# A change to a kernel

A Trainium2 kernel in Tile. Each change is traced through the code before it is run; then its result is given, and at the end why.

## The inputs

From the reference program:

~~~python
D_MODEL = 2048
BATCH = 1
SEQ = 256
DEPTH = 1
DEC_BATCH = 8
DEC_SEQ = 8
PAST_LEN = 2048
PAGE_SIZE = 128
W_A = D_MODEL // 4
N_HEADS_A = 4
CONV_K = 31
W_B = D_MODEL // 4
N_HEADS_B = 4
HEAD_B = W_B // N_HEADS_B
CHUNK = 128
W_C = D_MODEL // 2
SSM_GROUP = 16
N_GROUPS_C = W_C // SSM_GROUP
SSM_STATE = 64
W_MIX = W_A + W_B + W_C
D_IN = 2 * W_A + 2 * W_B + W_C
D_FF = -(-(8 * D_MODEL) // (3 * 256)) * 256
EPS = 1e-6
LOG_DT_MIN = -6.907755
LOG_DT_MAX = -2.302585
kernel_name = "hymba_conv_gmlp_s5_decode_step"
_first_inputs = setup_inputs
_narrow_inputs = setup_inputs
~~~

The reference program's inputs, by name, type and shape:

~~~text
x_prompt: float32 [1, 256, 2048]
x_sample: float32 [8, 8, 2048]
state_conv: float32 [1, 8, 30, 512]
state_ssm_re: float32 [1, 8, 64, 64]
state_ssm_im: float32 [1, 8, 64, 64]
g_mix: float32 [1, 2048]
w_in: float32 [1, 2048, 3072]
conv_w: float32 [1, 31, 512]
conv_b: float32 [1, 512]
ln_a_g: float32 [1, 512]
ln_a_b: float32 [1, 512]
ln_v_g: float32 [1, 512]
ln_v_b: float32 [1, 512]
w_s: float32 [1, 4, 128, 128]
b_s: float32 [1, 4, 128]
a_re: float32 [1, 64, 64]
a_im: float32 [1, 64, 64]
log_dt: float32 [1, 64]
b_re: float32 [1, 64, 64, 16]
b_im: float32 [1, 64, 64, 16]
c_re: float32 [1, 64, 16, 64]
c_im: float32 [1, 64, 16, 64]
d_skip: float32 [1, 64, 16]
w_glu: float32 [1, 64, 16, 32]
b_glu: float32 [1, 64, 32]
w_out: float32 [1, 2048, 2048]
g_ffn: float32 [1, 2048]
w_gu: float32 [1, 2048, 11264]
w_down: float32 [1, 5632, 2048]
g_final: float32 [2048]
~~~

## The kernel

This version passes the check below. Parts that the changes do not touch are left out, as marked.

~~~python
import math
from contextlib import ExitStack
import concourse.bass as bass
import concourse.tile as tile
from concourse import mybir
from concourse.masks import make_identity
F32 = mybir.dt.float32
F32R = mybir.dt.float32r
I32 = mybir.dt.int32
AF = mybir.ActivationFunctionType
ALU = mybir.AluOpType
PSUM = bass.MemoryType.PSUM
NT = 320
NP = 256
KC = 16
EPS = 1e-6
MAGIC = 12582912.0
MULT, ADD, SUB = ALU.mult, ALU.add, ALU.subtract
# ... lines 19 to 25 stand in the diff
        ctx.enter_context(tc.manual_schedule())
        _build(ctx, nc, tc, I, O)
class Vec:
    def __init__(self, v):
        self.v, self.t = v, 0.0
    def _add(self, out, fixed, per):
# ... lines 32 to 38 stand in the diff
    def scalar_tensor_tensor(self, out, a, s, b, op0, op1):
        self._add(out, 0.129, 0.00104)
        return self.v.scalar_tensor_tensor(out, a, s, b, op0=op0, op1=op1)
    def tensor_scalar(self, out, a, s1, s2, op0, op1=None):
        self._add(out, 0.129, 0.0006)
        if op1 is None:
            return self.v.tensor_scalar(out, a, s1, s2, op0=op0)
        return self.v.tensor_scalar(out, a, s1, s2, op0=op0, op1=op1)
    def tensor_copy(self, out, a):
        self._add(out, 0.068, 0.00104)
        return self.v.tensor_copy(out, a)
# ... lines 50 to 58 left out
class Later:
    def __init__(self, v):
        self.v, self.ops = v, []
    def __getattr__(self, name):
        return lambda *a, **k: self.ops.append(lambda: getattr(self.v, name)(*a, **k))
class Wait:
    def __init__(self, n):
        self.n = n
# ... lines 67 to 69 left out
class Side:
    def __init__(self, vec):
        self.vec, self.live, self.now, self.pe = vec, [], 0, 0.0
# ... lines 73 to 75 left out
        self.live.sort(key=lambda x: x.prio)
# ... lines 77 to 87 left out
    def run(self):
# ... lines 89 to 93 left out
        while self.vec.t <= self.pe:
# ... lines 95 to 105 left out
    def until(self, cond):
        while not cond():
# ... lines 108 to 113 left out
def _build(ctx, nc, tc, I, O):
    A, G, T = nc.scalar, nc.gpsimd, nc.tensor
    V = Vec(nc.vector)
    side = Side(V)
    wp = ctx.enter_context(tc.tile_pool(name="w", bufs=3))
    ap4 = ctx.enter_context(tc.tile_pool(name="a4", bufs=12))
    kp = ctx.enter_context(tc.tile_pool(name="k", bufs=1))
    dp = ctx.enter_context(tc.tile_pool(name="d", bufs=2, space=bass.MemoryType.DRAM))
    pacc = ctx.enter_context(tc.tile_pool(name="pacc", bufs=3, space=PSUM))
    psm = ctx.enter_context(tc.tile_pool(name="psm", bufs=2, space=PSUM))
    psc = ctx.enter_context(tc.tile_pool(name="psc", bufs=3, space=PSUM))
    mixers = ExitStack()
    mp = mixers.enter_context(tc.tile_pool(name="mix", bufs=1))
# ... lines 127 to 132 left out
    def a4(dt, name):
        return ap4.tile([128, 4, NT], dt, tag="a4", name=name)
    def tmp(tag, shape=(128, NT), dt=F32, bufs=1):
        return mp.tile(list(shape), dt, tag=tag, name=tag, bufs=bufs)
    units = []
    S = {}
    def unit(src, n, mm, cost, pre=None, post=None, whole=False, early=None):
        units.append(dict(src=src, n=n, mm=mm, cost=cost, pre=pre, post=post, whole=whole, early=early))
    def halves(u, n):
        return (slice(0, n // 2), slice(n // 2, n)) if u < 5 else (slice(0, n),)
    def load(u):
        if u < len(units):
            d = units[u]
            d["raw"] = wp.tile([128, d["n"]], F32, tag="raw", name="raw")
            for o in halves(2 * u, d["n"]):
                nc.sync.dma_start(d["raw"][:, o], d["src"][:, o])
    def split_hi(u):
        if u < len(units):
            d = units[u]
            d["hi"] = wp.tile([128, d["n"]], F32 if d["whole"] else F32R, tag="hi", name="hi")
            for o in halves(u, d["n"]):
                A.activation(d["hi"][:, o], d["raw"][:, o], AF.Copy)
    def split_lo(u):
        if u < len(units) and not units[u]["whole"]:
            d = units[u]
            d["lo"] = wp.tile([128, d["n"]], F32R, tag="lo", name="lo", bufs=2)
            for o in halves(u, d["n"]):
                V.tensor_tensor(d["lo"][:, o], d["raw"][:, o], d["hi"][:, o].bitcast(F32), op=SUB)
    class Box:
        ps = None
    def tile_units(src, rows, post, need=None, psum=acc):
        n = src.shape[1] // 128
        box = Box()
        def make(u, m):
# ... lines 167 to 171 left out
            def mm(hi, lo, a, b):
                r = rows()
                ps = box.ps[:, :NT]
                for j in range(a, b):
                    c = slice(j * 128, j * 128 + 128)
# ... lines 177 to 182 left out
        for u in range(0, n, 8):
            m = min(8, n - u)
            pre, mm = make(u, m)
            out.append((src[:, u * 128:(u + m) * 128], m * 128, mm, m * 0.44, pre,
                        (lambda: post(box.ps[:, :NT])) if u + m == n else None))
# ... lines 188 to 191 left out
    zero = tmp("g1")[:, 0:128]
    nc.vector.memset(zero, 0.0)
    wps = psm.tile([128, 512], F32, tag="sm", name="wps")
    for _ in range(11):
        T.matmul(wps[:, 0:128], zero, zero, start=True, stop=True)
    gcols = kp.tile([128, 3, KC], F32, name="gcols")
    nc.scalar.dma_start(gcols, I["gcols"])
# ... lines 199 to 201 left out
    A.activation(warm, epst, AF.Copy)
    xs = [a4(F32, "x") for _ in range(4)]
    def x_load(q, j, n):
        nc.sync.dma_start(xs[q][:, j:j + n, :], I["xT"][:, 4 * q + j:4 * q + j + n, :])
    prm = tmp("t2", (128, 256))[:, 0:96].rearrange("p (a b) -> p a b", a=3)
    nc.gpsimd.dma_start(prm, I["s5p"])
    cv = tmp("cv", (128, 4, 3))
    bgl = tmp("bgl", (128, 8, 2))
    dsk = tmp("dsk", (128, 8))
# ... lines 211 to 214 left out
    def samples(row):
        return row[:, ZS:ZS + 304].rearrange("p (s t) -> p s t", s=8)
    ones128 = kp.tile([128, 128], F32, name="ones128")
    G.memset(ones128, 1.0 / 128)
    ident = kp.tile([128, 128], F32, name="ident")
    make_identity(nc, ident)
    bds = []
    zrows = [dp.tile([128, ZW], F32, tag="zr", name="zr", bufs=4) for _ in range(4)]
    for i in range(2):
        b_ = tmp(f"bd{i}", (128, 2, 4, 5, 2, 16))
        G.memset(b_, 0.0)
# ... lines 226 to 233 stand in the diff
        big = "is" if shape[1] == NT else "ic"
        r0 = pool.tile(shape, F32, tag=big + "0", name=big + "0")
        A.activation(r0, var, AF.Abs_reciprocal_sqrt, bias=epst[:, 0:1], scale=1.0 / n)
        t = pool.tile(shape, F32, tag=big + "1", name=big + "1")
        A.activation(t, r0, AF.Square, scale=SQH / math.sqrt(n))
        if not neg:
            A.activation(r0, r0, AF.Copy, scale=-1.0)
# ... lines 241 to 244 left out
        V.scalar_tensor_tensor(r, t, 1.5, r0, op0=SUB, op1=MULT)
        yield None
        return r
    E = Later(V)
    cnt = [0]
    ppb = tmp("wv", (128, 1536))
    def pt(shape=(128, 32)):
        n = 1
        for d in shape[1:]:
            n *= d
        o = cnt[0]
        cnt[0] += n
        assert cnt[0] <= 1344
        v = ppb[:, o:o + n]
        return v if len(shape) == 2 else v.rearrange("p (a b) -> p a b", a=shape[1])
    def round_(out, x):
        E.tensor_scalar(out, x, MAGIC, None, op0=ADD)
        E.tensor_scalar(out, out, MAGIC, None, op0=SUB)
    def stt(out, a, s, b, op0, op1):
        E.scalar_tensor_tensor(out, a, s, b, op0=op0, op1=op1)
    def exp_(x):
        xc, n, r, p = pt(), pt(), pt(), pt()
        E.tensor_scalar(xc, x, -87.0, 88.0, op0=ALU.max, op1=ALU.min)
        E.tensor_scalar(n, xc, 1.4426950408889634, None, op0=MULT)
# ... lines 269 to 272 left out
        E.tensor_scalar(p, r, cs[0], None, op0=MULT)
        for c in cs[1:]:
            stt(p, p, c, r, ADD, MULT)
        E.tensor_scalar(n, n, 127.0, 8388608.0, op0=ADD, op1=MULT)
        ni = pt().bitcast(I32)
        E.tensor_copy(ni, n)
        out = pt()
# ... lines 280 to 283 left out
    da, th = pt(), pt()
    E.tensor_tensor(da, dt, ar, op=MULT)
    E.tensor_tensor(th, dt, ai, op=MULT)
    mag = exp_(da)
    mk, k5 = pt((128, 2, 32)), pt((128, 2, 32))
    E.tensor_scalar(k5[:, 0, :], th, 1.0 / math.pi, None, op0=MULT)
    E.tensor_scalar(k5[:, 1, :], th, 1.0 / math.pi, 0.5, op0=MULT, op1=SUB)
# ... lines 291 to 293 left out
    rr, r2, sp = pt((128, 2, 32)), pt((128, 2, 32)), pt((128, 2, 32))
# ... lines 295 to 297 left out
    thb = th[:, None, :].to_broadcast([128, 2, 32])
# ... lines 299 to 301 left out
    E.tensor_tensor(r2, rr, rr, op=MULT)
    cs = [(-1) ** (k // 2) / math.factorial(k) for k in range(15, 1, -2)]
    E.tensor_scalar(sp, r2, cs[0], None, op0=MULT)
# ... lines 305 to 307 left out
    hf, fr = pt((128, 2, 32)), pt((128, 2, 32))
    E.tensor_scalar(hf, k5, 0.5, None, op0=MULT)
    round_(fr, hf)
    E.tensor_tensor(fr, hf, fr, op=SUB)
    E.tensor_tensor(fr, fr, fr, op=MULT)
    E.tensor_scalar(fr[:, 0, :], fr[:, 0, :], -8.0, 1.0, op0=MULT, op1=ADD)
    E.tensor_scalar(fr[:, 1, :], fr[:, 1, :], 8.0, 1.0, op0=MULT, op1=SUB)
    E.tensor_tensor(sp, sp, fr, op=MULT)
    pw = tmp("pw", (128, 2, 5, 32))
    G.memset(pw[:, 0, 0, :], 1.0)
    G.memset(pw[:, 1, 0, :], 0.0)
# ... lines 319 to 349 stand in the diff
        V.tensor_tensor(d2, ai, ai, op=MULT)
        V.tensor_tensor(den, den, d2, op=ADD)
        V.reciprocal(rd, den)
        V.tensor_tensor(d2, den, rd, op=MULT)
        V.tensor_scalar(d2, d2, -1.0, 2.0, op0=MULT, op1=ADD)
        V.tensor_tensor(rd, rd, d2, op=MULT)
    def k_params():
        abi = pw[:, 1, 1, :]
        E.tensor_scalar(pr, pw[:, 0, 1, :], 1.0, None, op0=SUB)
        E.tensor_tensor(u1, pr, ar, op=MULT)
        E.tensor_tensor(u2, abi, ai, op=MULT)
        E.tensor_tensor(u1, u1, u2, op=ADD)
        E.tensor_tensor(kk[:, 0, :], u1, rd, op=MULT)
        E.tensor_tensor(u1, abi, ar, op=MULT)
# ... lines 364 to 377 stand in the diff
    hrows = [(xh[k // 4][:, k % 4, :], xl[k // 4][:, k % 4, :]) for k in range(KC)]
    def x_split(q, a=0, b=4):
        for j in range(a, b):
            g = gcols[:, 0, 4 * q + j:4 * q + j + 1]
            A.activation(xh[q][:, j, :], xs[q][:, j, :], AF.Copy, scale=g)
            V.scalar_tensor_tensor(xl[q][:, j, :], xs[q][:, j, :], g, xh[q][:, j, :].bitcast(F32), op0=MULT, op1=SUB)
    def norm_task():
        b, c = tmp("H", (128, 2, 4, NT)), tmp("U", (128, 2, 4, NT))
# ... lines 386 to 390 left out
        V.tensor_tensor(s, s, sq[1], op=ADD)
        yield Wait(3)
        V.tensor_tensor(sq[2], sq[2], sq[3], op=ADD)
        yield Wait(3)
        V.tensor_tensor(s, s, sq[2], op=ADD)
# ... lines 396 to 400 left out
        S["m"] = [a4(F32, "m") for _ in range(4)]
# ... lines 402 to 404 left out
        T.matmul(pv[:, :NT], ones128, ssq, start=True, stop=True)
        yield None
        S["rstd"] = yield from inv_sqrt(mp, pv[:, :NT], [128, NT], "rs", False, 16.0)
        pc = sm()
        for b_, o in enumerate((0, 128, 192)):
            T.matmul(pc[:, b_:b_ + 1], ssq[:, o:o + 128], ones128[:, 0:1], start=True, stop=True)
# ... lines 411 to 414 left out
    def post_gate(h):
        def f(ps):
            side.until(lambda: "rstd" in S)
            gs = S["gs", h] = tmp("gs", bufs=2)
            V.tensor_tensor(gs, ps, S["rstd"], op=MULT)
            A.activation(gs, gs, AF.Tanh, scale=0.5)
        return f
    def post_val(h):
        def f(ps):
            row, gs, r = S["row", h], S["gs", h], S["rstd"]
            V.scalar_tensor_tensor(gs, gs, 1.0, ps, op0=ADD, op1=MULT)
            V.scalar_tensor_tensor(row[:, 30:286], gs[:, 0:NP], 0.5, r[:, 0:NP], op0=MULT, op1=MULT)
            V.scalar_tensor_tensor(samples(row)[:, :, 30:38], gs[:, NP:].rearrange("p (s t) -> p s t", s=8), 0.5,
                                   r[:, NP:].rearrange("p (s t) -> p s t", s=8), op0=MULT, op1=MULT)
            side.add(0.3, conv_in(h))
# ... lines 430 to 441 stand in the diff
        while h and ("k", h - 1) not in S:
            yield Wait(1)
# ... lines 444 to 451 stand in the diff
            S["kps", h] = acc()
        return f
    def k_mm(h):
        def f(w, i):
            ps, z4 = S["kps", h], S["z4", h]
            o, n = (0, NP) if i < 3 else (NP, 64)
            taps = ((0, 1, 2), (3, 4, 5), (6, 7), range(8))[i]
            for j in taps:
                for g in range(4):
                    c = slice(32 * g, 32 * g + 32)
                    if i < 3:
                        x = z4[:, g, 4 * j:4 * j + NP]
                    else:
                        x = z4[:, g, ZS:ZS + 304].rearrange("p (s t) -> p s t", s=8)[:, :, 4 * j:4 * j + 8]
# ... lines 466 to 468 left out
    def k_post(h):
        def fn():
            side.until(lambda: S["of"] < 7)
            S["of"] += 1
            f = tmp("of", bufs=7)
            A.activation(f, S["kps", h][:, :NT], AF.Identity, bias=cv[:, h, 0:1])
# ... lines 475 to 479 left out
    def mix_a(h, f):
        while h and ("tail", h - 1) not in S:
# ... lines 482 to 484 left out
        T.matmul(yc[:, :NT], cent, f, start=True, stop=True)
        side.pe += 0.53
        side.add(3, mix_a_tail(h, yc, f))
    def mix_a_tail(h, yc, o):
        A.activation(o, yc[:, :NT], AF.Square)
        yield Wait(2)
        var = sm()
        T.matmul(var[:, :NT], ones128, o, start=True, stop=True)
        side.pe += 0.53
        yield Wait(2)
        r = yield from inv_sqrt(mp, var[:, :NT], [128, NT], None, True)
        V.tensor_tensor(r, yc[:, :NT], r, op=MULT)
        A.activation(o, r, AF.Tanh, scale=nhg[:, h, :], bias=hb[:, h, :])
        A.activation(r, r, AF.Identity, scale=nhg[:, h, :], bias=hb[:, h, :])
        yield Wait(2)
        V.scalar_tensor_tensor(o, o, 1.0, r, op0=ADD, op1=MULT)
        S["tail", h] = True
        stage[h] = o
    def a_units(h):
        ps = acc if h else sc
        return (tile_units(I["win"][8 + 2 * h], lambda: hrows, post_gate(h), psum=ps),
                tile_units(I["win"][9 + 2 * h], lambda: hrows, post_val(h), psum=ps))
    def post_cu(ct):
        def f(ps):
# ... lines 509 to 511 left out
            us, U = tmp("zc", (128, 4, 80), bufs=3), S["U"]
            for t, o in ((slice(0, NP), us[:, :, 0:64]), (slice(NP, NT), us[:, :, 64:80])):
                x, y = (z[:, t].rearrange("p (b r j) -> p j r b", b=8, j=4) for z in (ps, S["rstd"]))
                V.tensor_tensor(o.rearrange("p j (r b) -> p j r b", b=8), x, y, op=MULT)
            if ct % 2 == 0:
                S["du"] = dp.tile([128, 2, 4, 80], F32, tag="du", name="du")
            du = S["du"]
            side.add(0.1, u_layout(ct, us, du))
        return f
    def u_layout(ct, us, du):
        U = S["U"]
        yield Wait(2)
        nc.sync.dma_start(du[:, ct % 2], us)
        if ct % 2 == 1:
# ... lines 526 to 538 stand in the diff
            V.tensor_tensor(w1, kr, bld[:, x], op=MULT)
            yield None
            V.tensor_tensor(w2, ki, bld[:, y], op=MULT)
# ... lines 542 to 549 stand in the diff
        n, s0 = (3, 0) if step < 0 else (4, 1)
        sl = slice(p0, None if p0 + n * step < 0 else p0 + n * step, step)
        q = slice(4 * ct, 4 * ct + 4)
        def pb(ri):
            return bc(pw[:, ri, sl, q].rearrange("p s q -> p q s"))
        def xb(ri):
            return src[:, ri].unsqueeze(2).to_broadcast([128, 4, n, 16])
        for o, x, y, op in ((0, 0, 1, SUB), (1, 1, 0, ADD)):
# ... lines 558 to 564 stand in the diff
                op = ADD if op == SUB else SUB
            E.tensor_tensor(v1, v1, v2, op=op)
            yield "place"
            for g in range(2):
                s = slice(64 * g, 64 * g + 64)
                A.activation(bd[s, o, :, s0:s0 + n, g, :], v1[s], AF.Copy)
            yield None
    def power0(bd, src, slot):
        for g in range(2):
            s = slice(64 * g, 64 * g + 64)
            A.activation(bd[s, :, :, slot, g, :], src[s], AF.Copy)
    def cat(x):
        return x.rearrange("p j g c -> p (j g c)")
    def c_raw(ct):
        for k in (ct, ct + 1):
            if k < 8 and ("craw", k) not in S:
                S["craw", k] = tmp("craw", (128, 2, 4, 16), bufs=2)
                nc.gpsimd.dma_start(S["craw", k], I["s5c"][:, :, 4 * k:4 * k + 4, :])
        return S["craw", ct]
    def c_glu_w(ct):
# ... lines 585 to 598 stand in the diff
        S["P"] = True
    def c_states():
        H = S["H"] = tmp("H", (128, 2, 32, 88))
        S["F"] = tmp("F", (128, 2, 32, 9))
        S["scratch"] = tmp("lnv", (128, 2, 2, 2, 128))
        G.memset(H[:, :, :, 0], 0.0)
        side.add(0.59, c_inputs())
        for i in range(9):
            while i < 8 and side.now < S.get(("b due", i), 1e9):
                yield Wait(1)
# ... lines 609 to 614 stand in the diff
                    yield Wait(1)
                U = S["U"]
                for ri in range(2):
                    pe = sc()
                    for p in range(4):
                        T.matmul(pe[:, 80 * p:80 * p + 80], ps[ri][:, p, :], U[:, ct, p, :], start=True, stop=True)
                    A.activation(H[:, ri, 4 * ct:4 * ct + 4, 8:88], pe[:, :NT].rearrange("p (a q) -> p a q", a=4),
                                 AF.Copy)
# ... lines 623 to 626 left out
            if i < 8:
                ps = []
                for ri in range(2):
                    pt_ = sc()
                    for p in range(4):
                        T.transpose(pt_[:, 128 * p:128 * p + 128], cat(bds[i % 2][:, ri, p, 0:4]), ident)
                    P = tmp("P", (128, 4, 128), bufs=2)
                    A.activation(P, pt_.rearrange("p (a b) -> p a b", a=4), AF.Copy)
                    ps.append(P)
# ... lines 636 to 641 left out
    def recurrence(k):
        h = slice(16 * k, 16 * k + 16)
        H, F = S["H"][:, :, h], S["F"][:, :, h]
        h0 = S["h0"][:, :, h]
        wv = S["scratch"]
        def step(dst, src, p, n, to=None):
            shape = [128, 2, 16, n]
            r1, r2_ = (wv[:, k, i].rearrange("p a (b c) -> p a b c", b=16)[:, :, :, 0:n] for i in range(2))
            ar, ai = apw[:, 2:3, h, p - 1:p].to_broadcast(shape), apw[:, 0:2, h, p - 1:p].to_broadcast(shape)
            V.tensor_tensor(r1, ar, src, op=MULT)
            yield None
            V.tensor_tensor(r2_, ai, src[:, ::-1], op=MULT)
# ... lines 654 to 658 left out
        E = F[:, :, :, 1:9]
        row = [H[:, :, :, 8 * j:8 * j + 8] for j in range(11)]
        V.tensor_copy(E, row[8])
        yield None
        V.tensor_copy(row[8], h0)
        S["h0", k] = True
        yield None
        for j in range(1, 8):
            yield from step(row[j + 1] if j < 7 else E, row[j], 1, 8)
        yield from step(row[9], row[8], 1, 8)
        V.tensor_copy(row[0][:, :, :, 1:2], E[:, :, :, 0:1])
        yield "gap"
        for b in range(1, 8):
            yield from step(row[0][:, :, :, b + 1:b + 2] if b < 7 else F[:, :, :, 0:1], row[0][:, :, :, b:b + 1], 8, 1,
                            E[:, :, :, b:b + 1])
        yield from step(E, row[9], 1, 8, row[10])
        for j in range(1, 8):
            yield from step(row[j], row[0], j, 8)
        S["rec", k] = True
        if k:
            nc.gpsimd.dma_start(O["nss"], S["F"])
            S["lnv"] = tmp("lnv", (128, 2, 512))
            nc.gpsimd.dma_start(S["lnv"], I["lnv"].partition_broadcast(128))
    S["y"], S["glu"], S["T"], S["pow0"], S["mats"] = 0, 0, 0, 0, {}
    def c_mats():
        bb, m = S["bb"], S.pop("m")
        two = m[3].rearrange("p a b -> p (a b)")
        mv = [t.rearrange("p a b -> p (a b)").rearrange("p (r q s g c) -> p r q s g c", r=2, q=4, s=5, g=2)
              for t in m[:3]]
# ... lines 688 to 703 stand in the diff
                    while ("h0", 1) not in S:
                        yield Wait(1)
                    t = tmp("wv", (128, 1536))[:, 0:1280]
                    G.memset(t, 0.0)
# ... lines 708 to 716 stand in the diff
            for g in range(2):
                s = slice(64 * g, 64 * g + 64)
# ... lines 719 to 727 stand in the diff
                    T.matmul(pr_[32 * q:32 * q + 32, 0:128], bbd[:, ri, q].rearrange("p g c -> p (g c)"),
                             cat(bd[ct][:, ri, q, 0:4]), start=ri == 0, stop=ri == 1, tile_position=(0, 32 * q))
            side.pe += 0.6
# ... lines 731 to 754 stand in the diff
        H, U = S["H"], S["U"]
        side.add(0.3, c_glu())
        for i in range(8):
            while side.now < S.get(("mat due", i), 1e9) or i - S["glu"] >= 3 or ("rec", i // 4) not in S:
                yield Wait(1)
            bd, Tt = S["mats"].pop(i)
            py = sc()
            for p in range(4):
                o = py[:, 80 * p:80 * p + 80]
                T.matmul(o, cat(bd[:, 0, p, 1:5]), H[:, 0, 4 * i + p, 0:80], start=True, stop=False)
                T.matmul(o, cat(bd[:, 1, p, 1:5]), H[:, 1, 4 * i + p, 0:80], start=False, stop=False)
# ... lines 766 to 769 left out
            py = py[:, :NT].rearrange("p (a q) -> p a q", a=4)
            for c in (slice(0, 64), slice(64, 80)):
# ... lines 772 to 775 left out
    def z_layout(i, z):
        zc = S["zc", i] = tmp("zc", (128, 4, 80), bufs=3)
        dz = dp.tile([128, 4, 80], F32, tag="dz", name="dz")
# ... lines 779 to 784 left out
    def c_glu():
# ... lines 786 to 788 left out
        for ct in range(8):
            while side.now < S.get(("z due", ct), 1e9):
# ... lines 791 to 794 left out
            wg = c_glu_w(ct)
            pa, pg = sc(), sc()
            T.matmul(pg[:, :NT], wg[:, 1], zf, start=True, stop=True)
            T.matmul(pa[:, :NT], wg[:, 0], zf, start=True, stop=True)
# ... lines 799 to 801 left out
            t1, t2 = tmp("g1"), tmp("g2")
            A.activation(t2, pg[:, :NT], AF.Tanh, scale=0.5, bias=hbgl[:, ct, 1:2])
            A.activation(t1, pa[:, :NT], AF.Identity, scale=0.5, bias=hbgl[:, ct, 0:1])
# ... lines 805 to 807 left out
            o = tmp("oc")
            V.scalar_tensor_tensor(o.rearrange("p (q j) -> p j q", j=4), t2.rearrange("p (j q) -> p j q", j=4), 1.0,
                                   t1.rearrange("p (j q) -> p j q", j=4), op0=ADD, op1=MULT)
            if ct in (0, 4):
                while S["y"] < (4 if ct == 0 else 7):
                    yield Wait(1)
                half = (a4(F32R, "oh"), a4(F32R, "ol")) if ct else [tmp(f"bd{k}", (128, 4, NT), F32R) for k in range(2)]
            h, l = half[0][:, ct % 4, :], half[1][:, ct % 4, :]
            A.activation(h, o, AF.Copy)
            def rest(ct=ct, o=o, h=h, l=l):
                V.tensor_tensor(l, o, h.bitcast(F32), op=SUB)
            crows.append((h, l))
            yield Wait(2)
        rest()
        S["crows"] = crows
# ... lines 823 to 830 stand in the diff
        for h in range(4):
            for a, b in ((0, 128), (128, 192)):
                w = wst[:, h, a:b]
                G.affine_select(w, w, pattern=[[1, b - a]], base=a and 64, channel_multiplier=-1,
                                compare_op=ALU.is_ge, fill=0.0)
                yield Wait(1)
        S["masked"] = True
    def v_pre(u):
        def f():
            if u == 0:
                S["pv"] = [acc() for _ in range(3)]
        return f
    def v_early(u):
        def f():
            pk = S["pk", u] = tmp("gs", (128, NT), F32R, bufs=2)[:, 0:256].rearrange("p (a b) -> p a b", a=2)
            q, k = u // 2, 2 * (u % 2)
            for o, x in ((0, xl), (64, xh)):
                A.activation(pk[:, :, o:o + 64], x[q][:, k:k + 2, NP:], AF.Copy)
        return f
    def v_mm(u):
        def f(hi, lo, a, b):
            for j in range(a // 4, b // 4):
                k = 2 * u + j
                rh, rl = hrows[k]
                c = slice(512 * j, 512 * j + 512)
# ... lines 856 to 862 left out
    def v_post():
        side.until(lambda: S["y"] >= 5)
        vt = S["vt"] = tmp("wv", (128, 3, 512))
        p2 = S["pv"][2]
        V.tensor_scalar(vt[:, 0], S["pv"][0], S["rcol"][:, 0:1], None, op0=MULT)
        A.activation(vt[:, 1], S["pv"][1], AF.Copy, scale=S["rcol"][:, 1:2])
        A.activation(vt[0:64, 2], p2[0:64], AF.Copy)
        A.activation(vt[64:128, 2], p2[0:64], AF.Copy)
        V.tensor_tensor(vt[64:128, 2], p2[64:128], vt[64:128, 2], op=ADD)
        A.activation(vt[64:128, 2], vt[64:128, 2], AF.Copy, scale=S["rcol"][64:128, 2:3])
        S["b"] = side.add(2.5, b_task())
    def b_task():
        yield Wait(2)
        while "lnv" not in S:
# ... lines 877 to 886 left out
        for b in range(3):
            V.tensor_scalar(vt[:, b], vt[:, b], mv[:, b, 0:1], rv[:, b:b + 1], op0=SUB, op1=MULT)
# ... lines 889 to 893 left out
        nc.gpsimd.dma_start(O["ncv"], vt[64:128, 2])
        for h in range(4):
            while ("u", h) not in S or "masked" not in S:
                yield Wait(1)
            wst, o = S["wst"], S["u", h]
            px = sc()
            c = slice(128 * h, 128 * h + 128)
            T.matmul(px[:, 0:128], vt[:, 0, c], wst[:, h, 0:128], start=True, stop=True)
            T.matmul(px[:, 128:256], vt[:, 1, c], wst[:, h, 0:128], start=True, stop=True)
            T.matmul(px[:, 256:320], vt[:, 2, c], wst[:, h, 128:192], start=True, stop=True)
            side.pe += 0.6
            yield Wait(2)
            b = tmp("gs", bufs=2)
            V.tensor_tensor(b[:, 0:NP].rearrange("p (a b) -> p a b", a=2), px[:, 0:NP].rearrange("p (a b) -> p a b", a=2),
                            S["bs"][:, h, None, 0:128].to_broadcast([128, 2, 128]), op=ADD)
            V.tensor_tensor(b[:, NP:], px[:, NP:NT], S["bs"][:, h, 128:192], op=ADD)
# ... lines 910 to 913 left out
    def post_u(h):
        def f(ps):
# ... lines 916 to 919 left out
            o = S["u", h] = tmp("of", bufs=7)
            V.tensor_tensor(o, ps, S["rstd"], op=MULT)
        return f
    X = {}
    def need_c():
        side.until(lambda: "crows" in S)
        need_x()
    def need_x():
        if "xa" not in X:
# ... lines 929 to 935 stand in the diff
        t = [(a4(F32R, "oh"), a4(F32R, "ol")) for _ in range(2)]
        todo = list(range(8))
        while todo:
            ready = [j for j in todo if stage[j] is not None]
            if not ready:
                yield Wait(1)
# ... lines 942 to 945 left out
            A.activation(h, stage[j], AF.Copy)
            yield Wait(2)
            V.tensor_tensor(l, stage[j], h.bitcast(F32), op=SUB)
            S["of"] -= 1
            rows[j] = (h, l)
            yield None
    def post_oc(m):
        def f(ps):
            V.tensor_tensor(X["row"][m], ps, X["row"][m], op=ADD)
# ... lines 955 to 959 left out
    def need_ab():
        if "hh" not in Q:
            side.until(lambda: not side.live)
            mixers.close()
            fp = Q["fp"] = ctx.enter_context(tc.tile_pool(name="ffn", bufs=1))
            Q["hh"] = [fp.tile([128, 4, NT], F32R, tag=f"hh{i}", name=f"hh{i}") for i in range(4)]
            Q["hl"] = [fp.tile([128, 4, NT], F32R, tag=f"hl{i}", name=f"hl{i}") for i in range(4)]
            Q["rows"] = [(Q["hh"][k // 4][:, k % 4, :], Q["hl"][k // 4][:, k % 4, :]) for k in range(KC)]
            Q["ss"] = [fp.tile([128, NT], F32, name="ss2"), fp.tile([128, NT], F32, name="ss3")]
    def post_oab(m):
        def f(ps):
            x, fp = X["row"][m], Q["fp"]
            g = gcols[:, 1, m:m + 1]
            h, l = Q["rows"][m]
            q = fp.tile([128, NT], F32, tag="sq", name="sq", bufs=3)
            s = Q["ss"][0]
            V.tensor_tensor(x, ps, x, op=ADD)
            A.activation(h, x, AF.Copy, scale=g)
            A.activation(q, x, AF.Square)
            def rest():
                V.scalar_tensor_tensor(l, x, g, h.bitcast(F32), op0=MULT, op1=SUB)
                if m == 0:
                    G.tensor_copy(s, q)
                else:
                    (V if m == 15 else G).tensor_tensor(s, s, q, op=ADD)
                if m == 15:
                    after(1, total)
            def total():
                Q["pv"] = sm()
                T.matmul(Q["pv"][:, :NT], ones128, s, start=True, stop=True)
            after(1, rest)
        return f
    def rstd2(neg=False):
        if "rstd" not in Q:
            g = inv_sqrt(Q["fp"], Q["pv"][:, :NT], [128, NT], "rs2", neg, 16.0)
            while "rstd" not in Q:
# ... lines 996 to 1001 left out
    def post_g(f):
        def gate(ps):
            gs = Q["g", f] = Q["fp"].tile([128, NT], F32, tag="fg", name="fg", bufs=2)
# ... lines 1005 to 1012 left out
    def post_up(f):
        def fn(ps):
            fp = Q["fp"]
            if f % 4 == 0:
                if (f // 4) % 2:
                    Q["cur"] = a4(F32R, "fh"), a4(F32R, "fl")
                else:
                    Q["cur"] = (fp.tile([128, 4, NT], F32R, tag="fh", name="fh", bufs=4),
                                fp.tile([128, 4, NT], F32R, tag="fl", name="fl", bufs=4))
            ub = fp.tile([128, NT], F32, tag="fu", name="fu", bufs=2)
# ... lines 1023 to 1025 left out
            A.activation(h, ub, AF.Copy)
            V.tensor_tensor(l, ub, h.bitcast(F32), op=SUB)
            frows[f] = (h, l)
        return fn
    def post_d(b, m):
        def fn(ps):
            x, s = X["row"][m], Q["ss"][1]
# ... lines 1033 to 1035 left out
            q = Q["fp"].tile([128, NT], F32, tag="sq", name="sq", bufs=3)
            A.activation(q, x, AF.Square)
            A.activation(x, x, AF.Copy, scale=gcols[:, 2, m:m + 1])
            if m == 0:
                A.activation(warm, epst, AF.Abs_reciprocal_sqrt)
                G.tensor_copy(s, q)
            elif m < 15:
                G.tensor_tensor(s, s, q, op=ADD)
            else:
                Q["pv"] = sm()
                T.matmul(Q["pv"][:, :NT], ones128, s, start=True, stop=False)
                T.matmul(Q["pv"][:, :NT], ones128, q, start=False, stop=True)
# ... lines 1048 to 1055 left out
    for t in ORDER:
        if t[0] == "A":
            a_tiles(int(t[1]))
        elif t[0] == "K":
            h = int(t[1])
            unit(I["cwd"][h], 1024, k_mm(h), 5.1, k_pre(h), k_post(h), whole=True)
        elif t[0] == "C":
            add_tile(I["win"][int(t[1])], lambda: hrows, post_cu(int(t[1])))
        elif t[0] == "U":
            add_tile(I["win"][16 + int(t[1])], lambda: hrows, post_u(int(t[1])))
        else:
            for u in range(8):
                unit(I["wv"][u], 1024, v_mm(u), 3.7, v_pre(u), v_post if u == 7 else None, early=v_early(u))
    for m in range(16):
        add_tile(I["wout"][m][:, 1024:2048], lambda: S["crows"], post_oc(m), need=need_c)
    for m in range(16):
        add_tile(I["wout"][m][:, 0:1024], lambda: X["ab"], post_oab(m), need=need_ab)
    def gate_up(b):
        for f in range(*FF_BLOCKS[b]):
            add_tile(I["wgu"][f], lambda: Q["rows"], post_g(f))
            add_tile(I["wgu"][44 + f], lambda: Q["rows"], post_up(f))
    def down(b):
        f0, f1 = FF_BLOCKS[b]
        for m in range(16):
            add_tile(I["wdn"][m][:, f0 * 128:f1 * 128], lambda: [frows[f] for f in range(f0, f1)], post_d(b, m))
# ... lines 1081 to 1093 left out
    for f in E.ops[:8]:
# ... lines 1095 to 1102 left out
    V.t = 0.0
    for u, d in enumerate(units):
# ... lines 1105 to 1120 left out
        if u == 0:
            V.tensor_tensor(cent, ident, ones128, op=SUB)
            for p in range(4):
                s = slice(32 * p, 32 * p + 32)
                A.activation(id32[s, :], ident[s, s], AF.Copy)
            A.activation(gcols[:, 2], gcols[:, 2], AF.Copy, scale=-1.0)
        if u == 1:
            for t, n in ((cv, "cv"), (bgl, "bgl"), (dsk, "dsk")):
                nc.sync.dma_start(t, I[n])
        if u == 4:
            A.activation(hbgl, bgl, AF.Copy, scale=0.5)
            A.activation(nhg, cv[:, :, 1:2], AF.Copy, scale=-0.5)
# ... lines 1133 to 1144 stand in the diff
            d["pre"]()
        n = d["n"] // 128
        for i in range(4):
            if d["whole"]:
                d["mm"](d["hi"], i)
            else:
                d["mm"](d["hi"], d["lo"], n * i // 4, n * i // 4 + n // 4)
# ... lines 1152 to 1155 left out
        for k in ("raw", "hi", "lo", "mm", "pre", "post"):
# ... lines 1157 to 1161 left out
    def rows(q, a, b):
        return X["xa"][q][:, a:b, :]
    for E, q, a, b in ((G, 3, 0, 2), (G, 3, 2, 4), (V, 0, 0, 1), (V, 0, 1, 4), (V, 1, 0, 4), (V, 2, 0, 3), (V, 2, 3, 4)):
        E.tensor_tensor(rows(q, a, b), rows(q, a, b), r[:, None, :].to_broadcast([128, b - a, NT]), op=MULT)
    for E, q, a, b in ((nc.sync, 0, 0, 1), (nc.scalar, 0, 1, 4), (nc.sync, 3, 0, 2), (nc.scalar, 1, 0, 4),
                       (nc.sync, 3, 2, 4), (nc.scalar, 2, 0, 3), (nc.sync, 2, 3, 4)):
        E.dma_start(O["yT"][:, 4 * q + a:4 * q + b, :], rows(q, a, b))
_OUT = {
    "yT": (128, 16, 320), "rows": (4, 128, ZW), "nss": (128, 2, 32, 9), "ncv": (64, 512),
}
def layout(i):
# ... lines 1173 to 1179 left out
    a["xT"] = x.T.reshape(16, 128, 320).transpose(1, 0, 2)
# ... lines 1181 to 1185 left out
    a["wv"] = w[:, 1536:2048].reshape(8, 2, 128, 512).transpose(0, 2, 1, 3).reshape(8, 128, 1024)
# ... lines 1187 to 1196 left out
    rows = a["rows"] = np.zeros((4, 128, ZW), np.float32)
    rows[:, :, ZS:ZS + 304].reshape(4, 128, 8, 38)[..., 0:30] = f["state_conv"][0].reshape(8, 30, 4, 128).transpose(2, 3, 0, 1)
    a["lnv"] = np.stack([f["ln_v_g"][0], f["ln_v_b"][0]])
    bs = f["b_s"][0]
    a["bs"] = np.concatenate([bs, np.tile(bs[:, :8], (1, 8))], 1)
    ws = f["w_s"][0]
    wst = np.zeros((128, 4, 192), np.float32)
    wst[:, :, 0:128] = ws.transpose(2, 0, 1)
    for s in range(8):
        wst[64 + 8 * s:72 + 8 * s, :, 128 + 8 * s:136 + 8 * s] = ws[:, :8, :8].transpose(2, 0, 1)
    a["wst"] = wst
# ... lines 1208 to 1214 left out
    a["h0"] = np.stack([pairs(f["state_ssm_re"][0].transpose(1, 2, 0)), pairs(f["state_ssm_im"][0].transpose(1, 2, 0))], 1)
    a["dsk"] = f["d_skip"][0].reshape(8, 128).T
    a["bgl"] = f["b_glu"][0].reshape(8, 8, 2, 16).transpose(1, 3, 0, 2).reshape(128, 8, 2)
    wg = f["w_glu"][0].reshape(8, 8, 16, 2, 16)
    wb = np.zeros((8, 8, 16, 2, 8, 16), np.float32)
    for g in range(8):
        wb[:, g, :, :, g, :] = wg[:, g]
    a["wglu"] = wb.reshape(8, 128, 2, 128)
    return {k: np.ascontiguousarray(v) for k, v in a.items()}
def unlayout(r):
    import numpy as np
    y = r["yT"].transpose(2, 1, 0).reshape(320, 2048)
    ncp = r["rows"][:, :, 256:286].transpose(2, 0, 1).reshape(1, 1, 30, 512)
    ncs = r["rows"][:, :, ZS:ZS + 304].reshape(4, 128, 8, 38)[..., 8:].transpose(2, 3, 0, 1).reshape(1, 8, 30, 512)
# ... lines 1229 to 1233 left out
def kernel(**inputs):
# ... lines 1235 to 1238 left out
    I = {k: nc.dram_tensor(f"in_{k}", v.shape, F32, kind="ExternalInput").ap() for k, v in arrays.items()}
    O = {k: nc.dram_tensor(f"out_{k}", s, F32, kind="ExternalOutput").ap() for k, s in _OUT.items()}
    with tile.TileContext(nc) as tc:
        build(nc, tc, I, O)
    r = run_bass_kernel_spmd(nc, [{f"in_{k}": v for k, v in arrays.items()}], core_ids=[0])
    return unlayout({k: r.results[0][f"out_{k}"] for k in _OUT})
~~~

## The check

Each version is built for the chip and then run in the instruction-level simulator with its race detector on. The run must end, and the outputs must be finite and agree with the reference within bounds. A version can fail by a data race, a semaphore race, a deadlock, NaN or inf, wrong values, a read of memory that it has not written, or a refusal by the build. The simulator fills memory that was never written with NaN and refuses most reads of bytes that still belong to an earlier tile. Tile gives a tile its slot at its first write; tiles of one tag take their slots in the order in which the code first writes them, while other ready work may be reordered; a deadlock over slots is found when the kernel is built.

## Change 1, to the kernel above

~~~diff
--- before.py
+++ after.py
@@ -19,7 +19,7 @@
 FF_BLOCKS = [(0, 16), (16, 32), (32, 44)]
 SQH = math.sqrt(0.5)
 GAP = 3
-ORDER = "C0 C1 C2 K0 C3 C4 C5 C6 K1 C7 A2 U0 U1 K2 A3 V K3 U2 U3".split()
+ORDER = "C0 C1 C2 C3 K0 C4 C5 C6 C7 K1 A2 U0 A3 U1 K2 V K3 U2 U3".split()
 ZS, ZW, Z4 = 288, 596, 592
 def build(nc, tc, I, O):
     with ExitStack() as ctx:
@@ -32,7 +32,7 @@
         n = 1
         for d in out.shape[1:]:
             n *= d
-        self.t += fixed + per * n
+        self.t += max(fixed + per * n, 0.19)
     def tensor_tensor(self, out, a, b, op):
         self._add(out, 0.068, 0.00104)
         return self.v.tensor_tensor(out, a, b, op=op)
@@ -226,8 +226,9 @@
         bds.append(b_)
     bbd = tmp("bbd", (128, 2, 4, 2, 16))
     G.memset(bbd, 0.0)
-    kpad = tmp("kpad", (128, 7 * 32))
-    G.memset(kpad[:, 0:96], 0.0)
+    dks = [dp.tile([128, 224], F32, tag="dk", name="dk") for _ in range(2)]
+    for t in dks:
+        nc.scalar.dma_start(t[:, 0:96], zero[:, 0:96])
     cent = kp.tile([128, 128], F32, name="cent")
     id32 = kp.tile([128, 32], F32, name="id32")
     def inv_sqrt(pool, var, shape, tag, neg, n=1.0):
@@ -319,31 +320,8 @@
     E.tensor_tensor(pw[:, 0, 1, :], mag, sp[:, 1, :], op=MULT)
     E.tensor_tensor(pw[:, 1, 1, :], mag, sp[:, 0, :], op=MULT)
     u1, u2 = pt(), pt()
-    def cmul(o, x, y):
-        E.tensor_tensor(u1, pw[:, 0, x, :], pw[:, 0, y, :], op=MULT)
-        E.tensor_tensor(u2, pw[:, 1, x, :], pw[:, 1, y, :], op=MULT)
-        E.tensor_tensor(pw[:, 0, o, :], u1, u2, op=SUB)
-        E.tensor_tensor(u1, pw[:, 0, x, :], pw[:, 1, y, :], op=MULT)
-        E.tensor_tensor(u2, pw[:, 1, x, :], pw[:, 0, y, :], op=MULT)
-        E.tensor_tensor(pw[:, 1, o, :], u1, u2, op=ADD)
-    cmul(2, 1, 1)
-    cmul(3, 2, 1)
-    cmul(4, 2, 2)
-    apw = tmp("apw", (128, 3, 32, 8))
-    apu = tmp("t1", (128, 256)).rearrange("p (i a b) -> p i a b", i=2, a=32)
-    for i in range(2):
-        E.tensor_copy(apw[:, 2 - i, :, 0], pw[:, i, 4, :])
-    for n in (1, 2, 4):
-        x = [apw[:, 2 - i, :, 0:n] for i in range(2)]
-        y = [apw[:, 2 - i, :, n - 1:n].to_broadcast([128, 32, n]) for i in range(2)]
-        v1, v2 = apu[:, 0, :, 0:n], apu[:, 1, :, 0:n]
-        for i, j, op in ((0, 0, SUB), (1, 1, ADD)):
-            E.tensor_tensor(v1, x[0], y[j], op=MULT)
-            E.tensor_tensor(v2, x[1], y[1 - j], op=MULT)
-            E.tensor_tensor(apw[:, 2 - i, :, n:2 * n], v1, v2, op=op)
-    E.tensor_scalar(apw[:, 0], apw[:, 1], -1.0, None, op0=MULT)
     pr, kk = pt(), tmp("kk", (128, 2, 32))
-    rd = tmp("rd", (128, 32))
+    rd = tmp("oc")[:, 0:32]
     def rd_params(V):
         den, d2 = (tmp(t)[:, 0:32] for t in ("g1", "g2"))
         V.tensor_tensor(den, ar, ar, op=MULT)
@@ -364,14 +342,45 @@
         E.tensor_tensor(u2, pr, ai, op=MULT)
         E.tensor_tensor(u1, u1, u2, op=SUB)
         E.tensor_tensor(kk[:, 1, :], u1, rd, op=MULT)
+    rd_params(E)
+    k_params()
+    kk_done = len(E.ops)
+    def cmul(o, x, y):
+        n = o.stop - o.start
+        v1, v2 = (v[:, 0:n] for v in (w1, w2))
+        xr, xi = (pw[:, i, x:x + 1, :].to_broadcast([128, n, 32]) for i in range(2))
+        E.tensor_tensor(v1, xr, pw[:, 0, y, :], op=MULT)
+        E.tensor_tensor(v2, xi, pw[:, 1, y, :], op=MULT)
+        E.tensor_tensor(pw[:, 0, o, :], v1, v2, op=SUB)
+        E.tensor_tensor(v1, xr, pw[:, 1, y, :], op=MULT)
+        E.tensor_tensor(v2, xi, pw[:, 0, y, :], op=MULT)
+        E.tensor_tensor(pw[:, 1, o, :], v1, v2, op=ADD)
+    w1, w2 = pt((128, 2, 32)), pt((128, 2, 32))
+    cmul(slice(2, 3), 1, slice(1, 2))
+    cmul(slice(3, 5), 2, slice(1, 3))
+    apw = tmp("apw", (128, 3, 32, 8))
+    apu = tmp("t1", (128, 256)).rearrange("p (i a b) -> p i a b", i=2, a=32)
+    for i in range(2):
+        E.tensor_copy(apw[:, 2 - i, :, 0], pw[:, i, 4, :])
+    for n in (1, 2, 4):
+        x = [apw[:, 2 - i, :, 0:n] for i in range(2)]
+        y = [apw[:, 2 - i, :, n - 1:n].to_broadcast([128, 32, n]) for i in range(2)]
+        v1, v2 = apu[:, 0, :, 0:n], apu[:, 1, :, 0:n]
+        for i, j, op in ((0, 0, SUB), (1, 1, ADD)):
+            E.tensor_tensor(v1, x[0], y[j], op=MULT)
+            E.tensor_tensor(v2, x[1], y[1 - j], op=MULT)
+            E.tensor_tensor(apw[:, 2 - i, :, n:2 * n], v1, v2, op=op)
+    E.tensor_scalar(apw[:, 0], apw[:, 1], -1.0, None, op0=MULT)
     def params():
         for i, f in enumerate(E.ops[8:]):
             f()
+            if i + 8 == kk_done:
+                S["kk"] = True
             if i % 3 == 2:
                 yield Wait(1)
-        S["kk"] = True
-    rd_params(E)
-    k_params()
+                while V.t > side.pe + 4:
+                    yield Wait(1)
+        S["params"] = True
     def bc(x, n=16):
         return x.unsqueeze(len(x.shape)).to_broadcast(list(x.shape) + [n])
     xh, xl = [a4(F32R, "xh") for _ in range(4)], [a4(F32R, "xl") for _ in range(4)]
@@ -430,12 +439,11 @@
         return f
     def row_load(h):
         S["row", h] = tmp("row", (128, ZW), bufs=2)
-        nc.sync.dma_start(S["row", h], I["rows"][h])
+        G.dma_start(S["row", h], I["rows"][h])
     def conv_in(h):
         row = zrows[h]
         yield Wait(2)
-        nc.sync.dma_start(row, S["row", h])
-        nc.sync.dma_start(O["rows"][h], S["row", h])
+        G.dma_start(row, S["row", h])
         yield Wait(5)
         if h < 2:
             row_load(h + 2)
@@ -444,8 +452,8 @@
         z4 = S["z4", h] = tmp("z4", (128, 4, Z4))
         base = row[0:1, 0:1]
         for g in range(4):
-            nc.sync.dma_start(z4[:, g], bass.AP(tensor=base.tensor, offset=base.offset + 32 * g * ZW,
-                                                ap=[[1, 4], [ZW, 32], [1, Z4]]))
+            G.dma_start(z4[:, g], bass.AP(tensor=base.tensor, offset=base.offset + 32 * g * ZW,
+                                           ap=[[1, 4], [ZW, 32], [1, Z4]]))
     def k_pre(h):
         def f():
             side.until(lambda: ("z4", h) in S)
@@ -526,13 +534,13 @@
             yield Wait(5)
             for j in range(4):
                 nc.sync.dma_start(U[32 * j:32 * j + 32, ct - 1:ct + 1],
-                                  du[:, :, j, :].rearrange("(p g) t q -> g t p q", p=4))
+                            du[:, :, j, :].rearrange("(p g) t q -> g t p q", p=4))
             S["U due", ct // 2] = side.now + 4
     def bb_task():
         while "kk" not in S:
             yield Wait(1)
         bb = S["bb"] = tmp("bb", (128, 2, 32, 16))
-        w12 = tmp("wv", (128, 2, 32, 16))
+        w12 = tmp("H", (128, 2, 32, 16))
         w1, w2 = w12[:, 0], w12[:, 1]
         kr, ki = bc(kk[:, 0, :]), bc(kk[:, 1, :])
         for o, x, y, op in ((0, 0, 1, SUB), (1, 1, 0, ADD)):
@@ -542,8 +550,6 @@
             yield "gap"
             V.tensor_tensor(bb[:, o], w1, w2, op=op)
             yield None
-        h0 = S["h0"] = tmp("wv", (128, 1536))[:, 0:512].rearrange("p (a b c) -> p a b c", a=2, b=32)
-        nc.gpsimd.dma_start(h0, I["h0"])
         side.add(0.6, c_states())
         side.add(0.7, c_mats())
     def powers(E, bd, ct, src, p0, step, tags):
@@ -558,7 +564,6 @@
             t_ = tags[2 * o:2 * o + 2] if len(tags) == 4 else tags
             v1, v2 = (tmp(t, (128, 320 if t[0] == "g" else 256))[:, 0:64 * n].rearrange("p (a b c) -> p a b c", a=4, b=n) for t in t_)
             E.tensor_tensor(v1, pb(0), xb(x), op=MULT)
-            yield None
             E.tensor_tensor(v2, pb(1), xb(y), op=MULT)
             yield "gap"
             if step > 0:
@@ -585,14 +590,14 @@
         for k in (ct, ct + 1):
             if k < 8 and ("wg", k) not in S:
                 S["wg", k] = tmp("wg", (128, 2, 128), bufs=2)
-                nc.sync.dma_start(S["wg", k], I["wglu"][k])
+                G.dma_start(S["wg", k], I["wglu"][k])
         return S["wg", ct]
     def c_inputs():
         src = S["src"] = [S["bb"][:, :, 4 * ct:4 * ct + 4, :] for ct in range(8)]
         for ct in range(8):
             while ct - S["T"] >= 2:
                 yield Wait(1)
-            for y in powers(V, bds[ct % 2], ct, src[ct], 3, -1, ("t1", "t2", "g1", "g2")):
+            for y in powers(V, bds[ct % 2], ct, src[ct], 3, -1, ("g1", "g2")):
                 if y == "place":
                     yield Wait(2)
             S["b due", ct] = side.now + 3
@@ -609,6 +614,11 @@
             if i < 8:
                 power0(bds[i % 2], S["src"][i], 3)
                 yield Wait(2)
+            if i == 1:
+                while "params" not in S:
+                    yield Wait(1)
+                h0 = S["h0"] = tmp("wv", (128, 1536))[:, 0:512].rearrange("p (a b c) -> p a b c", a=2, b=32)
+                nc.gpsimd.dma_start(h0, I["h0"])
             ct = i - 1
             if ct >= 0:
                 while side.now < S.get(("U due", ct // 2), 1e9):
@@ -688,16 +698,11 @@
         bd = mv + [bds[0], None] + mv
         raw = {}
         def pool():
-            while "P" not in S:
-                yield Wait(1)
-            c_raw(0)
             for t in m[:3]:
-                G.memset(t, 0.0)
-                yield Wait(1)
+                A.activation(t, ones128[:, None, 0:1].to_broadcast([128, 4, NT]), AF.Copy, scale=0.0)
+                yield None
             for ct in range(8):
-                while S["pow0"] < ct:
-                    yield Wait(1)
-                raw[ct] = r = c_raw(ct)
+                r = c_raw(ct)
                 while ct >= 3 and "E" not in S or ct >= 5 and S["y"] < ct - 4:
                     yield Wait(1)
                 if ct == 4:
@@ -708,9 +713,13 @@
                     bd[4] = t.rearrange("p (r q s g c) -> p r q s g c", r=2, q=4, s=5, g=2)
                     yield Wait(1)
                 V.tensor_scalar(r[:, 1], r[:, 1], -1.0, None, op0=MULT)
-                for y in powers(V, bd[ct], ct, r, 1, 1, ("t1", "t2", "g1", "g2") if ct < 5 else ("t1", "t2")):
+                yield None
+                power0(bd[ct], r, 0)
+                for y in powers(V, bd[ct], ct, r, 1, 1, ("t1", "t2")):
                     if y == "place":
-                        yield Wait(3)
+                        yield Wait(2)
+                    else:
+                        yield None
                 S["pow due", ct] = side.now + 1
         side.add(0.69, pool())
         for ct in range(8):
@@ -719,9 +728,6 @@
                 A.activation(bbd[s, :, :, g, :], bb[s, :, 4 * ct:4 * ct + 4, :], AF.Copy)
             while side.now < S.get(("pow due", ct), 1e9):
                 yield Wait(1)
-            power0(bd[ct], raw[ct], 0)
-            S["pow0"] = ct + 1
-            yield Wait(3)
             pr_ = sc()
             for q in range(4):
                 for ri in range(2):
@@ -731,24 +737,24 @@
             side.add(0.4, mat_t(ct, pr_, bd[ct], two))
             yield Wait(2)
     def mat_t(ct, pr_, bd, two):
-        while ct and ("kpad", ct - 1) not in S:
+        while ct > 1 and ("kpad", ct - 2) not in S:
             yield Wait(1)
-        A.activation(kpad[:, 128:224], pr_[:, 32:128], AF.Copy)
-        yield Wait(3)
-        V.scalar_tensor_tensor(kpad[:, 96:128], id32, dsk[:, ct:ct + 1], pr_[:, 0:32], op0=MULT, op1=ADD)
+        kpad = tmp("kpad", (128, 128), bufs=2)
+        A.activation(kpad[:, 32:128], pr_[:, 32:128], AF.Copy)
+        V.scalar_tensor_tensor(kpad[:, 0:32], id32, dsk[:, ct:ct + 1], pr_[:, 0:32], op0=MULT, op1=ADD)
         if ct in (0, 1, 5, 6):
             o = 512 * (ct % 5)
             Tt = two[:, o:o + 512].rearrange("p (a b) -> p a b", a=4)
         else:
             Tt = tmp("Tt", (128, 4, 128)) if ct in (2, 7) else tmp("P", (128, 4, 128), bufs=2)
-        dk = dp.tile([128, 224], F32, tag="dk", name="dk")
-        yield Wait(5)
-        nc.sync.dma_start(dk, kpad)
+        dk = dks[ct % 2]
+        yield Wait(2)
+        nc.sync.dma_start(dk[:, 96:224], kpad)
         S["kpad", ct] = True
-        yield Wait(1)
+        yield Wait(3)
         for j in range(4):
             nc.sync.dma_start(Tt[32 * j:32 * j + 32],
-                              dk[:, (3 - j) * 32:(3 - j) * 32 + 128].rearrange("(p g) x -> g p x", p=4))
+                        dk[:, (3 - j) * 32:(3 - j) * 32 + 128].rearrange("(p g) x -> g p x", p=4))
         S["mats"][ct] = bd, Tt
         S["mat due", ct] = side.now + 3
     def c_out():
@@ -823,8 +829,8 @@
     def b_load():
         t = tmp("z4", (128, 2, 4, 192))
         bs, wst = S["bs"], S["wst"] = t[:, 0], t[:, 1]
-        nc.sync.dma_start(bs, I["bs"].partition_broadcast(128))
-        nc.sync.dma_start(wst, I["wst"])
+        G.dma_start(bs, I["bs"].partition_broadcast(128))
+        G.dma_start(wst, I["wst"])
         side.add(0.8, b_mask())
     def b_mask():
         wst = S["wst"]
@@ -929,7 +935,7 @@
             X["xa"] = [a4(F32, "xa") for _ in range(4)]
             X["row"] = [X["xa"][k // 4][:, k % 4, :] for k in range(KC)]
             for q in range(4):
-                nc.gpsimd.dma_start(X["xa"][q], I["xT"][:, 4 * q:4 * q + 4, :])
+                nc.sync.dma_start(X["xa"][q], I["xT"][:, 4 * q:4 * q + 4, :])
             side.add(6, split_ab())
     def split_ab():
         rows = X["ab"] = [None] * 8
@@ -1133,12 +1139,17 @@
             A.activation(hb, cv[:, :, 2:3], AF.Copy, scale=0.5)
         if u == 2:
             side.add(0.9, norm_task())
+        if u in (100, 102, 104, 106):
+            h = (u - 100) // 2
+            nc.sync.dma_start(O["rows"][h], zrows[h])
         if u == 2:
             nc.sync.dma_start(bld, I["s5b"])
             row_load(0)
             row_load(1)
         if u == 0:
             side.add(0.5, params())
+        if u == 6:
+            c_raw(0)
         if u == 9:
             side.add(0.65, bb_task())
         if d["pre"]:
~~~

### Trace

**Step 1. Hunks, in order.**
- ORDER: K0, K1, U1, K2 move behind C tiles or U/A tiles.
- `Vec._add`: a floor of 0.19 per op in the Python time model.
- kpad/dks: the fixed `kpad` goes; two DRAM tiles of tag `dk` get columns 0:96 from `zero`.
- Parameter block: `rd` moves to tag `oc`; `rd_params`, `k_params` come before `cmul`, which is widened; `w1`, `w2` join `ppb`; the flags become `kk` and `params`, with a throttle.
- `row_load`, `conv_in`, `z4`, `wg`, `bs`, `wst` DMAs move to G; the `rows` output is later taken from `zrows`.
- `bb_task`: `w12` moves from tag `wv` to `H`; `h0` moves into `c_states` at i == 1.
- `c_inputs`: tags `g1`, `g2` only; `powers` loses one yield.
- `pool`: no `P` wait, zeroing on ScalarE, `power0` moved inside, tags `t1`, `t2`.
- `mat_t`: `kpad` of 128 columns, bufs 2, DRAM `dks[ct % 2]`.
- `xa` loads move to sync; `c_raw(0)` at u == 6; `rows` stores at u 100 to 106.

**Step 2. ORDER and time model.** The same 19 tokens are present: C0–C7, K0–K3, A2, A3, U0–U3, V. `k_pre` waits through `side.until(lambda: ("z4", h) in S)`, so a moved K unit still finds its z4. The floor changes only emission order.

**Step 3. The dk padding.** `zero = tmp("g1")[:, 0:128]` is memset before the new DMA reads `zero[:, 0:96]`. Is `g1` taken too soon? The next printed `g1` tile is `den`, first written when the E ops are emitted, after that DMA in program order, so its slot waits for the DMA. Columns: old kpad had 0:96 zero, 96:128 the diagonal block, 128:224 the rest. New `kpad[:, 0:32]` and `kpad[:, 32:128]` go to `dk[:, 96:224]`. For j = 0 the read is columns 96:224, for j = 3 it is 0:128; all are written. The mapping is unchanged.

**Step 4. Reuse of dk and kpad.** ct = 0 and 1 pass the guard `ct > 1`. ct = 2 waits for `("kpad", 0)`, set right after `nc.sync.dma_start(dk[:, 96:224], kpad)`, so kpad 0 has no later reader. Can ct = 2 overwrite dk 0 before the Tt reads of ct = 0? If that write is emitted after the four reads, Tile's WAR tracking holds it. Reads of ct = 0 come Wait(3) after its flag; ct = 2 writes after its guard and a further `yield Wait(2)`. With guard passed at tick f at the earliest, the write is at f+2 and the read at f+3: by count alone the write could come first. But c_mats must pass `yield Wait(2)` and the pow due of ct 2 after `side.add(0.4, mat_t(ct, ...))` of ct 1, and ct 1 itself follows ct 0. A whole pool round with a "place" Wait(2) for each of two parts, plus gaps, lies between consecutive ct. mat_t(2) therefore is created two rounds after mat_t(0), whose reads come after Wait(2)+Wait(3). The spacing of rounds closes it, for the last pair (5, 7) too.

**Step 5. cmul.** `cmul(slice(2, 3), 1, slice(1, 2))` gives pw2 = pw1·pw1. `cmul(slice(3, 5), 2, slice(1, 3))` gives pw3 = pw2·pw1 and pw4 = pw2·pw2. Real part is xr·yr − xi·yi, imaginary xr·yi + xi·yr. Shapes: n = 1 and 2, views `[128, n, 32]`; correct. `w1`, `w2` add 128 columns to ppb; the printed `pt` calls, with two exp_ calls assumed, come to about 1100 against `assert cnt[0] <= 1344`. Some `pt` calls may be in lines left out.

**Step 6. The kk flag.** `kk_done = len(E.ops)` after `k_params()`. The flag is set once op index kk_done has run, one past the last kk write. rd in `oc` is last read by `k_params`; the next `oc` tile is in `c_glu`, far later. den and d2 in `g1`, `g2` end before kk, so c_inputs may take those tags.

**Step 7. Readers before params ends.** c_inputs reads pw slots 3, 2, 1; the writers of slots 3 and 2 are among the 12 cmul ops after kk. Params (0.5) emits three per Wait(1), so about four waits. bb_task (0.65) needs two rounds with a "gap" each before adding c_states, which adds c_inputs. So pw 2 and 3 come first unless the throttle `V.t > side.pe + 4` holds params; likely the throttle bites rarely there. Pool reads pw 1 to 4 and takes `t1`, where apu lies, and `t2`, where prm lies, without any `params` test. 33 ops follow kk, about eleven waits; bb's rounds plus three zeroing steps cover a similar span, and bb_task is only added at u == 9. A `t1` write emitted before the last apu op would make a slot cycle. Side's loop is left out, so the margin is unproven; no printed line shows the bad order.

**Step 8. wv and H.** h0 waits for `"params" in S`, set after the last ppb access; recurrence reads h0 and apw after that. w12 in `H` precedes c_states' H because bb adds c_states last. Norm's `b` in `H`: its pc matmuls follow `S["rstd"]` without a printed yield, and C posts use rstd. Likely closed, though no printed line makes `bb_task` wait for rstd before it writes w12.

**Step 9. pool.** Zeroing with `AF.Copy, scale=0.0` on ones128 gives exact zeros in F32, a legal ScalarE write over m[:3]. power0 now follows the `E` and `y` tests and the setting of `bd[4]`. Tile craw ct−1 has no reader once `c_raw(ct)` loads ct+1. Dropping `P` matters only for shared tags; c_inputs now uses `g1`, `g2`, so the two no longer collide. `pow due` follows power0.

**Step 10. DMA moves.** The Trainium skill's DMA page says that two DMAs on one queue are not ordered; the order zrows write → z4 read rests on Tile's tracking, not on G. Plain copies are legal on SWDGE. The `rows` store reads zrows, a full 596-column copy, in the `dp` pool, which outlives `mixers.close()`. xa on sync: its slot waits are on instructions emitted before; the weight loads behind it serve later units, so no cycle shows.

**Step 11. PSUM in mat_t.** ScalarE and VectorE both read pr_ in one bank; the skill's PSUM page calls that a collision, and Tile's bank tracking serializes it. Both evacuations now come in one step, so pr_ is held more briefly.

**Step 12. Weighing.** No certain fault follows from the printed lines. The riskiest access is pool's `t1` and `t2` against apu and prm. It is held by params' priority 0.5 and the delay through bb_task, not by a flag; were it to fail, a slot deadlock at build would come first. The forecast is a pass with that reservation.

Verdict before the run: it passes the check (chance of passing: 64 in 100).

### Result

The version deadlocked.

~~~text
DeadlockException: Deadlock detected!
Tile t1_992 (needed by I-994, InstTensorTensor from kernel.py::38) is waiting for a slot of tag 't1' (without tag= or offset=, a tile's tag is its name) of pool 'mix' (bufs=1); all of that tag's slots are held by t1_145.
Tile craw_1183 (needed by I-1184, InstDMACopy from kernel.py::587) is waiting for a slot of tag 'craw' (without tag= or offset=, a tile's tag is its name) of pool 'mix' (bufs=2); all of that tag's slots are held by craw_497, craw_978.
If the tiles on a line above must be live at the same time, raise bufs= for their tag or give some of them another tag.
  line 1252, in kernel: with tile.TileContext(nc) as tc:
~~~

## Trying a fix

Steps 7 and 12 name it: t1_145 is apu, t1_992 a tile of pool's `powers`, written at I-994 while apu operations remain unemitted. craw_1183 then waits behind craw_497 and craw_978. Readers of pw and t1 need flags; pool needs `params`, c_inputs the finished cmul.

~~~diff
--- before.py
+++ after.py
@@ -359,4 +359,5 @@
     cmul(slice(2, 3), 1, slice(1, 2))
     cmul(slice(3, 5), 2, slice(1, 3))
+    pw_done = len(E.ops)
     apw = tmp("apw", (128, 3, 32, 8))
     apu = tmp("t1", (128, 256)).rearrange("p (i a b) -> p i a b", i=2, a=32)
@@ -377,4 +378,6 @@
             if i + 8 == kk_done:
                 S["kk"] = True
+            if i + 8 == pw_done:
+                S["pw"] = True
             if i % 3 == 2:
                 yield Wait(1)
@@ -594,4 +597,6 @@
         return S["wg", ct]
     def c_inputs():
+        while "pw" not in S:
+            yield Wait(1)
         src = S["src"] = [S["bb"][:, :, 4 * ct:4 * ct + 4, :] for ct in range(8)]
         for ct in range(8):
@@ -702,4 +707,6 @@
                 A.activation(t, ones128[:, None, 0:1].to_broadcast([128, 4, NT]), AF.Copy, scale=0.0)
                 yield None
+            while "params" not in S:
+                yield Wait(1)
             for ct in range(8):
                 r = c_raw(ct)
~~~

Pool now writes `t1` only after the last apu operation is emitted, so the slot cycle goes, and the craw wait behind it. c_inputs reads pw only after cmul. Params waits on neither task, so no new wait cycle shows. The risks are the throttle inside a left-out part of `until`, and a fault in later dk, Tt or craw reuse that the build had hidden. Chance of passing: 77 in 100.

The patched version passed the check.

The pass confirms that making `pool` wait for `params` removes the slot cycle; the patched version was not run on a chip. The patch cures the fault. It gives up `pool`'s multiplies beside the last `params` operations, but keeps the zeroing there. The `pw` wait was not tested alone, so its need is not proven. `mat_t` still sets `S["kpad", ct]` before its four reads of `dk`, with only counted waits between.

## Why change 1 failed

A tile takes its slot at its first write and keeps it while later operations use it, so under `tc.manual_schedule()` a one-slot tag must not be opened by another task while its holder still has accesses that come later on the engine that writes the new tile. That a tile takes its slot at its first write comes from the check's description. Before the change `S["kk"]` was set after the whole `params` loop, and `bb_task`, which adds `c_mats`, waited for it.

On a chip. The build stops while the instructions are being ordered, so no program exists and nothing reaches a chip.

The trace in hindsight. Step 7 found the place and the mechanism: "Pool reads pw 1 to 4 and takes `t1`, where apu lies". It then let it go because "the throttle bites rarely there" and because bb's rounds plus three zeroing steps "cover a similar span". Its 33 ops are right, but a span is no order: `while V.t > side.pe + 4` sets no fixed number of turns. Comparing the old position of `S["kk"] = True`, after the loop, with the new one shows that the barrier was lost.

Step 7 also states the condition too widely. A `t1` tile opened and finished before the first `apu` write makes no slot cycle; one opened between `apu`'s first and last access does. It lists `t2` and prm equally, though no printed op after `kk_done` reads prm by name. Step 12 rests on the same ground: priority and the delay through bb_task did not hold the access, though the step rightly named a slot deadlock at build as the form a failure would take.

Step 7's reading of pw in c_inputs rests on the same kind of span. The patched version puts a flag there too, though no run showed that access going wrong. Step 4 closes the reuse of `dk` with "The spacing of rounds closes it"; that is a span as well, and the pass shows only that this emission order came out right.

Step 9 says that dropping `P` "matters only for shared tags". It also removed a wait that could hold `pool` back. The patched version still lacks `P`, and its `params` wait supplies the order for `t1`.

To carry over. When a completion flag is moved earlier inside a task that is emitted in turns with others, list every tile the rest of that task still uses. Each task that takes the same single-slot tag, or reads what is still to be written, then needs a flag wait unless the code already orders it in another way. Priorities and counted waits do not supply that order.
